# A change to a kernel

A Trainium2 kernel in Tile for eight cores. Each change is traced through the code before it is run; then its result is given, and at the end why.

## The inputs

From the reference program:

~~~python
D_MODEL = 2048
BATCH = 1
SEQ = 512
DEPTH = 1
HG_HEADS = 8
HG_HEAD_DIM = 128
HG_WIDTH = HG_HEADS * HG_HEAD_DIM
ML_HEADS = 4
ML_QK_DIM = 128
ML_V_DIM = 256
ML_QK_WIDTH = ML_HEADS * ML_QK_DIM
ML_V_WIDTH = ML_HEADS * ML_V_DIM
ML_CONV = 4
CHUNK = 64
D_FF = 5632
FFN_CONV = 3
EPS = 1e-6
SPLIT_SIZES = (HG_WIDTH, HG_WIDTH, HG_WIDTH, HG_WIDTH, 2 * ML_QK_WIDTH, ML_V_WIDTH, ML_V_WIDTH, ML_HEADS, ML_HEADS, D_MODEL, D_MODEL)
IN_WIDTH = sum(SPLIT_SIZES)
FG_OFFSET = sum(SPLIT_SIZES[:8])
kernel_name = "hybrid_hgrn2_mlstm_convffn_block"
_drawn_inputs = setup_float32
def setup_float32(seed: int = 0) -> dict:
    key = jax.random.key(0)
    ks = jax.random.split(key, 24)
    f32 = jnp.float32
    def nrm(k, shape, scale):
        return jax.random.normal(k, shape, f32) * scale
    def gains(k, shape):
        return 1.0 + nrm(k, shape, 0.05)
    b_in = nrm(ks[6], (DEPTH, IN_WIDTH), 0.02)
    b_in = b_in.at[:, FG_OFFSET:FG_OFFSET + ML_HEADS].add(jnp.linspace(3.0, 6.0, ML_HEADS, dtype=f32))
    return {
        "x": nrm(ks[0], (BATCH, SEQ, D_MODEL), 1.0),
        "norm_mix_pre": gains(ks[1], (DEPTH, D_MODEL)),
        "norm_mix_post": gains(ks[2], (DEPTH, D_MODEL)),
        "norm_ffn_pre": gains(ks[3], (DEPTH, D_MODEL)),
        "norm_ffn_post": gains(ks[4], (DEPTH, D_MODEL)),
        "w_in": nrm(ks[5], (DEPTH, D_MODEL, IN_WIDTH), D_MODEL ** -0.5),
        "b_in": b_in,
        "hg_lb_logits": nrm(ks[7], (DEPTH + 1, HG_WIDTH), 0.1),
        "hg_norm": gains(ks[8], (DEPTH, HG_WIDTH)),
        "ml_conv_w": nrm(ks[9], (DEPTH, ML_CONV, 2 * ML_QK_WIDTH), ML_CONV ** -0.5),
        "ml_conv_b": nrm(ks[10], (DEPTH, 2 * ML_QK_WIDTH), 0.02),
        "ml_norm": gains(ks[11], (DEPTH, ML_V_WIDTH)),
        "w_up_a": nrm(ks[12], (DEPTH, HG_WIDTH, D_MODEL), HG_WIDTH ** -0.5),
        "w_up_b": nrm(ks[13], (DEPTH, ML_V_WIDTH, D_MODEL), ML_V_WIDTH ** -0.5),
        "w_out": nrm(ks[14], (DEPTH, D_MODEL, D_MODEL), D_MODEL ** -0.5),
        "ffn_w_gate": nrm(ks[15], (DEPTH, D_MODEL, D_FF), D_MODEL ** -0.5),
        "ffn_w_up": nrm(ks[16], (DEPTH, D_MODEL, D_FF), D_MODEL ** -0.5),
        "ffn_conv_w": nrm(ks[17], (DEPTH, FFN_CONV, D_FF), FFN_CONV ** -0.5),
        "ffn_conv_b": nrm(ks[18], (DEPTH, D_FF), 0.02),
        "ffn_w_down": nrm(ks[19], (DEPTH, D_FF, D_MODEL), D_FF ** -0.5),
    }
def setup_float32(seed=0):
    import zlib
    import numpy as np
    out = dict(_drawn_inputs(seed))
    spreads = {}
    factors = {'hg_lb_logits': 6.629, 'ml_conv_b': 6.63, 'ffn_conv_b': 4.901}
    for name, (base, spread) in spreads.items():
        noise = np.random.default_rng([zlib.crc32(name.encode()), seed]).standard_normal(out[name].shape)
        drawn = base * np.exp(spread * noise) if base else spread * noise
        out[name] = __import__('jax').numpy.asarray(drawn.astype(out[name].dtype))
    for name, factor in factors.items():
        out[name] = (out[name] * factor).astype(out[name].dtype)
    return out
def setup_inputs():
    return {k: jnp.asarray(v).astype(jnp.bfloat16) for k, v in setup_float32(0).items()}
~~~

## The kernel

This version passes the check below. Parts that the changes do not touch are left out, as marked.

~~~python
import numpy as np
from concourse import bass, mybir
BF = mybir.dt.bfloat16
F32 = mybir.dt.float32
ALU = mybir.AluOpType
ACT = mybir.ActivationFunctionType
AX = mybir.AxisListType
ALL = ("core_a", "core_b", "hbm")
EPS = 1e-6
D = 2048
T = 512
H = 256
K1 = 1024
def input_shard_spec():
    return {
        "norm_mix_post": (None, ALL),
        "norm_ffn_pre": (None, ALL),
        "norm_ffn_post": (None, ALL),
        "hg_lb_logits": (None, ALL),
        "hg_norm": (None, ALL),
        "ml_norm": (None, ALL),
        "w_up_a": (None, None, ALL),
# ... lines 23 to 30 left out
def _tables():
    i = np.arange(128)
    le = (i[:, None] <= i[None, :])
    maskbig = np.where(le, 0.0, 1e4)
    hgmask = (le & (i[:, None] // 64 == i[None, :] // 64)).astype(np.float64)
    sel = np.zeros((8, 16))
    for r in range(8):
        sel[r, 0:8] = (np.arange(8) // 2 == r // 2)
        sel[r, 8:12] = (np.arange(4) == r // 2)
        sel[r, 12:16] = (np.arange(4) == r // 2)
    big = np.concatenate([le.astype(np.float64), maskbig, hgmask], axis=1)
    return np.eye(128, dtype=np.float32), big.astype(np.float32), sel.astype(np.float32)
def kernel(tc, ins, outs):
    nc = tc.nc
    V, S, PE, G, SP = nc.vector, nc.scalar, nc.tensor, nc.gpsimd, nc.sync
# ... lines 46 to 49 left out
    sel_d = nc.inline_tensor(sel_np, name="tab_sel")
    x_d = ins["x"][0]
    win = ins["w_in"][0].rearrange("(k p) n -> p k n", p=128)
    bin_ = ins["b_in"][0]
    GROUPS = [list(range(8))]
    with (
        tc.sbuf_pool(name="P", bufs=1) as P,
        tc.sbuf_pool(name="C", bufs=1) as C,
        tc.psum_pool(name="ps", bufs=4) as PS,
        tc.manual_schedule(),
    ):
        def at(off_k, shape, dt, name):
            return P.tile(shape, dt, name=name, offset=int(off_k * K1))
        def region(lo, hi):
            pos = [lo * K1]
            def alloc(shape, dt, name):
                n = int(np.prod(shape[1:])) * (4 if dt == F32 else 2)
                t = P.tile(shape, dt, name=name, offset=int(pos[0]))
                pos[0] += -(-n // 32) * 32
                assert pos[0] <= hi * K1, name
                return t
            return alloc
        xt = [at(4 * j, [128, D], BF, f"x{j}") for j in range(4)]
        Wiv = at(16, [128, 16, 264], BF, "Wiv")
        Wqk = at(24.5, [128, 16, 128], BF, "Wqk")
        Wf = at(28.5, [128, 16, 128], BF, "Wf")
        Wq = at(32.5, [128, 16, 128], BF, "Wq")
        Wga = at(40, [128, 16, 256], BF, "Wga")
        Wog = at(48, [128, 16, 256], BF, "Wog")
        Wgb = at(56, [128, 16, 256], BF, "Wgb")
        hT = at(64, [128, 2, 16, H], BF, "hT")
        qkrec = at(80, [128, 8, T], BF, "qkrec")
        Wfu = at(88.5, [128, 16, 640], BF, "Wfu")
        yrec = at(111, [128, 8, 2, T], BF, "yrec")
        Wua = at(127, [128, 8, 256], BF, "Wua")
        Wub = at(131, [128, 8, 256], BF, "Wub")
        mrec = at(135, [128, 8, 2, T], BF, "mrec")
        u_a = at(160, [128, 8, 2, H], BF, "u_a")
        junk = at(152, [128, D], BF, "junk")
        xo = at(108.5, [128, 4, 256], BF, "xo")
        sgf = at(152, [128, T], F32, "sgf")
        kk = at(154, [128, T], F32, "kk")
        expb = at(168, [128, T], F32, "expb")
        Mbc = at(170, [128, T], F32, "Mbc")
        Dt = at(172, [128, 4, 128], F32, "Dt")
        hn = at(174, [128, 4, 128], F32, "hn")
        bcum = at(170, [128, T], F32, "bcum")
        expn = at(158, [128, T], F32, "expn")
        RX = region(0, 16)
        RU = region(176, 190.6)
        RV = region(36.5, 40)
        ident_f = C.tile([128, 128], F32, name="ident_f")
        big = C.tile([128, 384], F32, name="big")
        tri, maskbig = big[:, 0:128], big[:, 128:256]
        ident = C.tile([128, 128], BF, name="ident")
        ones_bf = C.tile([128, 128], BF, name="ones_bf")
        hgmask = C.tile([128, 128], mybir.dt.uint16, name="hgmask")
        ones_f = C.tile([128, 128], F32, name="ones_f")
        mhalf = C.tile([128, 8], F32, name="mhalf")
        epsc = C.tile([128, 1], F32, name="epsc")
        sel = C.tile([128, 16], F32, name="sel")
        prow1 = C.tile([38, 128], BF, name="prow1")
        prowf = at(172, [4, 704], BF, "prowf")
        pf = C.tile([128, 80], F32, name="pf")
        bivb = C.tile([128, 520], BF, name="bivb")
        g3b = C.tile([128, 256], BF, name="g3b")
        ld = lambda dst, src: SP.dma_start(out=dst, in_=src)
        XS = 1280
        for j in range(2):
            ld(xt[j][:, 0:XS], x_d[j * 128:(j + 1) * 128, 0:XS])
            ld(xt[j][:, XS:], x_d[j * 128:(j + 1) * 128, XS:])
        b1 = ins["b_in"][0:1, :]
        pid = SP.partition_id()
        head = pid // 2
        qkoff = (pid // 2) * 128 + (pid % 2) * 512
        paced = []
        hold = []
        uop = []
        def big_ld(dst, src, depth=2):
            i = SP.dma_start(out=dst, in_=src)
            for o in paced[-depth:][:1] * (len(paced) >= depth) + hold:
                tc.add_manual_dep(i.ins, o.ins.name,
                                  mybir.DependencyInfo(mybir.DependencyClass.Sync, mybir.DependencyReason.DATA))
            hold.clear()
            paced.append(i)
        wcol = lambda dst, off, n: ld(dst, win[:, :, bass.ds(off, n)])
        kview = lambda n, lo, hi: ins[n][0].rearrange("(k p) n -> p k n", p=128)[:, :, lo:hi]
        S.dma_start(out=ident_f[:], in_=id_d[:, :])
        S.dma_start(out=prow1[0:16, :], in_=ins["norm_mix_pre"][0].rearrange("(k p) -> k p", p=128))
        for c in range(0, 16, 4):
            ld(Wga[:, c:c + 4, :], win[:, c:c + 4, bass.ds(pid * 256 + 7176, 256)])
        ld(xt[2][:], x_d[256:384, :])
        ld(xt[3][:], x_d[384:512, :])
        bg = bin_[7176:11272].rearrange("(m r p) -> m r p", m=2, p=128)
        for m in range(2):
            ld(prow1[22 + 2 * m:24 + 2 * m, :], bg[m, bass.ds(pid * 2, 2), :])
        ld(prow1[20:21, :], b1[:, bass.ds(qkoff + 4096, 128)])
        ld(prow1[21:22, :], ins["ml_conv_b"][0:1, bass.ds(qkoff, 128)])
        ld(prow1[26:30, :], ins["ml_conv_w"][0][:, bass.ds(qkoff, 128)])
        b4 = bin_[0:4096].rearrange("(m h p) -> m h p", m=4, p=128)
        ld(prow1[16:20, :], b4[:, bass.ds(pid, 1), :].rearrange("m o p -> m (o p)"))
        wcol(Wqk[:], qkoff + 4096, 128)
        ld(prow1[30:32, :], ins["hg_lb_logits"][:, :])
        ld(prow1[32:33, :], ins["hg_norm"][:, :])
        ld(prow1[33:34, :], ins["ml_norm"][:, :])
        ld(prow1[34:36, :], ins["norm_mix_post"][0].rearrange("(b p) -> b p", p=128))
        ld(prow1[36:38, :], ins["norm_ffn_pre"][0].rearrange("(b p) -> b p", p=128))
        wcol(Wf[:], pid * 128 + 1024, 128)
        ld(prowf[0:3, :], ins["ffn_conv_w"][0])
        ld(prowf[3:4, :], ins["ffn_conv_b"][0:1, :])
        ld(bivb[:, 0:128], b1[:, bass.ds(pid * 128 + 2048, 128)].broadcast_to([128, 128]))
        wcol(Wiv[:, :, 0:128], pid * 128 + 2048, 128)
        ld(bivb[:, 128:256], b1[:, bass.ds(pid * 128 + 5120, 128)].broadcast_to([128, 128]))
        ld(bivb[:, 256:264], b1[:, 7168:7176].broadcast_to([128, 8]))
        ld(Wiv[:, :, 256:264], win[:, :, 7168:7176])
        wcol(Wiv[:, :, 128:256], pid * 128 + 5120, 128)
        wcol(Wq[:], pid * 128, 128)
        ld(sel[:], sel_d[bass.ds(pid, 1), :].broadcast_to([128, 16]))
        ld(big[:], big_d[:, :])
        wcol(Wog[:, :, 0:128], pid * 128 + 6144, 128)
        ld(bivb[:, 264:392], b1[:, bass.ds(pid * 128 + 6144, 128)].broadcast_to([128, 128]))
        ld(bivb[:, 392:520], b1[:, bass.ds(pid * 128 + 3072, 128)].broadcast_to([128, 128]))
        wcol(Wog[:, :, 128:256], pid * 128 + 3072, 128)
        ld(xo[:], x_d.rearrange("(j p) d -> p j d", p=128)[:, :, bass.ds(pid * 256, 256)])
        ld(g3b[:], ins["norm_ffn_post"][0:1, :].broadcast_to([128, 256]))
        V.memset(ones_bf[:], 1.0)
        V.memset(ones_f[:], 1.0)
        V.memset(mhalf[:], -0.5)
        V.memset(epsc[:], EPS)
        V.tensor_copy(ident[:], ident_f[:])
        def rsq(dst, src, n, scale):
            V.tensor_scalar(dst, src, scale, EPS, ALU.mult, ALU.add)
            G.tensor_tensor(out=dst, in0=dst, in1=mhalf[:, 0:n], op=ALU.pow)
        nsem = [0]
        def send(cc, dst, src):
            sem = cc.sems[nsem[0]]
            nsem[0] += 1
            inc = cc.remote_dma_broadcast_einops(dst, src, remote_sem=sem, repeat="R p f -> S p R f")
            cc.wait_inc(sem, inc, acquire=[dst])
        hsl = [slice(0, H), slice(H, T)]
        ssr = [C.tile([128, 8, 2], F32, name=f"ssr{i}") for i in range(2)]
        strec = [C.tile([128, 8, 6], F32, name=f"strec{i}") for i in range(2)]
        hqb = C.tile([128, 1], F32, name="hqb")
        ssx = C.tile([128, 4], F32, name="ssx")
        sga = C.tile([128, 2, T], BF, name="sga")
        sgb = C.tile([128, 2, T], BF, name="sgb")
        xoT = C.tile([128, 2, T], BF, name="xoT")
        uu = [u_a, None]
        W1 = region(0, 16)
        def mm16(p, W, c0, n0, n1, k0=0, k1=16):
            for k in range(k0, k1):
                if n1 - n0 == T:
                    PE.matmul(p[:].rearrange("p (h t) -> p h t", h=2), W[:, k, c0:c0 + 128], hT[:, :, k, :],
                              start=(k == 0), stop=(k == 15))
                else:
                    PE.matmul(p[:], W[:, k, c0:c0 + 128], hT[:, n0 // H, k, :], start=(k == 0), stop=(k == 15))
        def h_tok(j, k):
            return hT[:, j // 2, k, (j % 2) * 128:(j % 2) * 128 + 128]
        def proj(W, c0, n0, n1, tag="mm"):
            p = PS.tile([128, n1 - n0], F32, name="pp", tag=tag)
            mm16(p, W, c0, n0, n1)
            return p
        def gate_half(W, dst, col, hh, blocks):
            for b in blocks:
                p = proj(W, b * 128, hh * H, (hh + 1) * H)
                S.activation(dst[:, b, hsl[hh]], p[:], ACT.Sigmoid, bias=pf[:, col + b:col + b + 1])
        qab = {}
        def up_part(hh, b):
            sl = hsl[hh]
            qa = PS.tile([128, H], F32, name="qa", tag="mm")
            for r in range(8):
                PE.matmul(qa[:], Wua[:, r, b * 128:(b + 1) * 128], yrec[:, r, 0, sl], start=(r == 0), stop=(r == 7))
            qb = PS.tile([128, H], F32, name="qb", tag="mm")
            for r in range(8):
                PE.matmul(qb[:], Wub[:, r, b * 128:(b + 1) * 128], yrec[:, r, 1, sl], start=(r == 0), stop=(r == 7))
            qab[hh, b] = qa, qb
        def up_merge(cc, hh, b):
            sl = hsl[hh]
            qa, qb = qab[hh, b]
            i = 2 * hh + b
            V.tensor_tensor(m1[b][:], qa[:], sga[:, b, sl], ALU.mult)
            V.tensor_tensor(m2[b][:], qb[:], sgb[:, b, sl], ALU.mult)
            V.tensor_tensor(mg[i][:], m1[b][:], m2[b][:], ALU.add)
            send(cc, mrec[:, :, b, sl], mg[i][:])
        def wout_half(cc, hh, blocks=(0, 1)):
            sl = hsl[hh]
            for b in blocks:
                p = PS.tile([128, H], F32, name="pmo", tag="mm")
                for i in range(16):
                    bb, r = i // 8, i % 8
                    PE.matmul(p[:], Wout[:, 2 * r + bb, b * 128:(b + 1) * 128], mrec[:, r, bb, sl],
                              start=(i == 0), stop=(i == 15))
                g1c = pf[:, 34 + b:35 + b]
                V.tensor_scalar(mo1[:, b, sl], p[:], g1c, None, ALU.mult)
                S.activation(sqs[b][:, 0, :], p[:], ACT.Square)
                V.tensor_tensor(sqs[b][:, 1, :], mo1[:, b, sl], xoT[:, b, sl], ALU.mult)
                V.tensor_tensor(sqs[b][:, 2, :], mo1[:, b, sl], mo1[:, b, sl], ALU.mult)
        def wout_stats(cc, hh):
            pst = PS.tile([128, 6], F32, name="pst", tag="ra", bufs=2)
            for jj in range(2):
                for s in (0, 2, 1):
                    for b in range(2):
                        PE.matmul(pst[:, jj * 3 + s:jj * 3 + s + 1], sqs[b][:, s, jj * 128:(jj + 1) * 128],
                                  ones_bf[:, 0:1], start=(b == 0), stop=(b == 1))
            V.tensor_copy(stt[hh][:], pst[:])
            send(cc, strec[hh][:], stt[hh][:])
        def stats(hh):
            h2 = slice(2 * hh, 2 * hh + 2)
            V.tensor_reduce(st6[:], strec[hh][:].rearrange("p r s -> p s r"), AX.X, ALU.add)
            s3 = st6[:].rearrange("p (j s) -> p j s", s=3)
            rsq(r1[:, h2], s3[:, :, 0], 2, 1.0 / D)
            diags(r1, dg1, hh)
            bcast(dg1, r1b, hh)
            V.tensor_tensor(t2[:], s3[:, :, 2], r1[:, h2], ALU.mult)
            V.scalar_tensor_tensor(t2[:], s3[:, :, 1], 2.0, t2[:], ALU.mult, ALU.add)
            V.tensor_tensor(t2[:], t2[:], r1[:, h2], ALU.mult)
            V.tensor_tensor(t2[:], t2[:], ssx[:, h2], ALU.add)
            rsq(r2[:, h2], t2[:], 2, 1.0 / D)
        def diags(rc, dg, hh):
            for jj in range(2):
                c = rc[:, 2 * hh + jj:2 * hh + jj + 1]
                V.tensor_scalar(dg[jj][:], ident_f[:], c, None, ALU.mult)
                if len(dg) == 4:
                    V.scalar_tensor_tensor(dg[2 + jj][:], ident_f[:], c, dg[jj][:], ALU.mult, ALU.subtract)
        def bcast(dg, rb, hh):
            pb = PS.tile([128, 2, 128], F32, name="pb", tag="ra", bufs=2)
            n = len(dg)
            for jj in range(2):
                for i in range(jj, n, 2):
                    PE.matmul(pb[:, jj, :], ones_bf[:], dg[i][:], start=(i == jj), stop=(i >= n - 2))
            S.copy(rb[:, hsl[hh]], pb[:].rearrange("p j t -> p (j t)"))
        def make_u(cc, hh):
            sl = hsl[hh]
            for b in range(2):
                V.tensor_tensor(x2T[:, b, sl], mo1[:, b, sl], r1b[:, sl], ALU.mult)
                V.tensor_tensor(x2T[:, b, sl], x2T[:, b, sl], xoT[:, b, sl], ALU.add)
                uop.append(V.tensor_scalar(us[hh][:, b, :], x2T[:, b, sl], pf[:, 36 + b:37 + b], None, ALU.mult))
                send(cc, uu[hh][:, :, b, :], us[hh][:, b, :])
        with tc.collective(
            replica_groups=GROUPS,
            shared_outs=[qkrec[:], yrec[:], mrec[:], ssr[0][:], ssr[1][:], u_a[:], strec[0][:]],
            sems=15,
        ) as cc:
            warm = PS.tile([128, 128], F32, name="warm", tag="ro", bufs=2)
            def keep_warm(n):
                for _ in range(n):
                    PE.matmul(warm[:], ones_bf[:], ones_bf[:], start=True, stop=True)
            ssp = C.tile([128, 8], F32, name="ssp")
            sspd = C.tile([128, 2], F32, name="sspd")
            rx = C.tile([128, 4], F32, name="rx")
            diag = [C.tile([128, 128], BF, name=f"diag{j}") for j in range(4)]
            dg1 = diag[0:2]
            cj = lambda t, j: t[:, j:j + 1]
            def xss(j, n=1152):
                S.activation(junk[:, 0:n], xt[j][:, 0:n], ACT.Square, accum_out=cj(ssp, 2 * j))
                V.scalar_tensor_tensor(junk[:, n:], xt[j][:, n:], 1.0, xt[j][:, n:], ALU.mult, ALU.mult,
                                       accum_out=cj(ssp, 2 * j + 1))
            def xrs(j):
                V.tensor_scalar(sspd[:], ssp[:, 2 * j:2 * j + 2], 1.0 / D, EPS, ALU.mult, ALU.add, accum_out=cj(rx, j))
                G.tensor_tensor(out=cj(rx, j), in0=cj(rx, j), in1=mhalf[:, 0:1], op=ALU.pow)
            def xdiag(j):
                V.tensor_scalar(diag[j][:], ident[:], cj(rx, j), None, ALU.mult)
            rbx = at(151, [128, T], BF, "rbx")
            def xev(dst, src, k, eng):
                if eng == "a":
                    S.activation(dst, src, ACT.Copy, scale=pf[:, k:k + 1])
                else:
                    V.tensor_scalar(dst, src, pf[:, k:k + 1], None, ALU.mult)
            def xtr0(k):
                pt = PS.tile([128, H], BF, name="pt", tag=("ra", "ro")[k % 2], bufs=2)
                for j in range(2):
                    PE.transpose(pt[:, j * 128:(j + 1) * 128], xt[j][:, k * 128:(k + 1) * 128], ident[:])
                xev(hT[:, 0, k, :], pt[:], k, "va"[k % 2])
            def xtr1(j, i):
                pt = PS.tile([128, 2, 128], BF, name="pt", tag=("ra", "ro")[i % 2], bufs=2)
                for c in range(2):
                    k = 2 * i + c
                    PE.transpose(pt[:, c, :], xt[j][:, k * 128:(k + 1) * 128], ident[:])
                for c in range(2):
                    xev(h_tok(j, 2 * i + c), pt[:, c, :], 2 * i + c, "vavvavva"[i])
            def xrb(hh):
                pb = PS.tile([128, H], F32, name="pb", tag="ra", bufs=2)
                for jj in range(2):
                    PE.matmul(pb[:, jj * 128:(jj + 1) * 128], ones_bf[:], diag[2 * hh + jj][:], start=True, stop=True)
                V.tensor_copy(rbx[:, hsl[hh]], pb[:])
            def hscale(hh, c):
                v = hT[:, hh, 4 * c:4 * c + 4, :]
                V.tensor_tensor(v, v, rbx[:, hsl[hh]].rearrange("p (o t) -> p o t", o=1).broadcast_to([128, 4, H]), ALU.mult)
            def ga_evac(p, b, hh):
                V.tensor_tensor(p[:], p[:], rbx[:, hsl[hh]], ALU.mult)
                S.activation(sga[:, b, hsl[hh]], p[:], ACT.Sigmoid, bias=pf[:, 22 + b:23 + b])
            keep_warm(30)
            xss(0, XS)
            pfp = PS.tile([128, 72], BF, name="pfp", tag="ro", bufs=2)
            PE.transpose(pfp[:, 0:16], prow1[0:16, :], ident[0:16, 0:16])
            V.tensor_copy(pf[:, 0:16], pfp[:, 0:16])
            keep_warm(6)
            pga = [PS.tile([128, H], F32, name="pga", tag="mm") for _ in range(2)]
            LAG = 8
            for k in range(16 + LAG):
                if k < 16:
                    xtr0(k)
                if k >= LAG:
                    q = k - LAG
                    for b in range(2):
                        mm16(pga[b], Wga, b * 128, 0, H, q, q + 1)
                if k == 12:
                    xrs(0)
                    xss(1, XS)
                    xrs(1)
                if k == 15:
                    xdiag(0)
                    xdiag(1)
                if k == LAG + 10:
                    xrb(0)
                    hscale(0, 0)
                    hscale(0, 1)
            for i in range(8):
                xtr1(2, i)
            hscale(0, 2)
            hscale(0, 3)
            xss(2)
            xrs(2)
            pfp2 = PS.tile([128, 72], BF, name="pfp2", tag="ro", bufs=2)
            PE.transpose(pfp2[:, 0:38], prow1[:], ident[0:38, 0:38])
            V.tensor_copy(pf[:, 16:38], pfp2[:, 16:38])
            xdiag(2)
            pgb0 = PS.tile([128, H], F32, name="pga", tag="mm")
            for i in range(10):
                if i < 8:
                    xtr1(3, i)
                if i >= 2:
                    mm16(pgb0, Wga, 0, H, T, 2 * i - 4, 2 * i - 2)
            xss(3)
            xrs(3)
            xdiag(3)
            for b in range(2):
                ga_evac(pga[b], b, 0)
            pqk = PS.tile([128, T], F32, name="pqk", tag="mm")
            for k in range(16):
                PE.matmul(pqk[:, 0:H], Wqk[:, k, :], hT[:, 0, k, :], start=(k == 0), stop=(k == 15))
                if k == 8:
                    xrb(1)
            for c in range(4):
                hscale(1, c)
            ga_evac(pgb0, 0, 1)
            sspv = ssp[:].rearrange("p (j s) -> p j s", s=2)
            V.tensor_tensor(ssx[:], sspv[:, :, 0], sspv[:, :, 1], ALU.add)
            V.tensor_tensor(pf[:, 38:40], pf[:, 34:36], pf[:, 36:38], ALU.mult)
            V.tensor_scalar(hqb[:], pf[:, 16:17], 0.5, None, ALU.mult)
            uq = RX([128, 3 + T], BF, "uq")
            acq = RX([128, T], F32, "acq")
            sgc = RX([128, T], BF, "sgc")
            qk1 = RX([128, T], BF, "qk1")
            qkT = RX([128, 2, T], BF, "qkT")
            G.memset(uq[:, 0:3], 0.0)
            reset = RU([128, T], BF, "reset")
# ... lines 407 to 419 left out
            S.activation(uq[:, 3:], p[:], ACT.Identity, bias=pf[:, 20:21])
            V.tensor_scalar(acq[:], uq[:, 3:], pf[:, 29:30], pf[:, 21:22], ALU.mult, ALU.add)
            for j in range(3):
                V.scalar_tensor_tensor(acq[:], uq[:, j:j + T], pf[:, 26 + j:27 + j], acq[:], ALU.mult, ALU.add)
            S.activation(sgc[:], acq[:], ACT.Sigmoid)
            V.tensor_tensor(qk1[:], acq[:], sgc[:], ALU.mult)
            send(cc, qkrec[:], qk1[:])
            SP.dma_start(out=qkT[:], in_=qkrec[:, bass.ds(head * 2, 2), :])
            big_ld(Wgb[:], win[:, :, bass.ds(pid * 256 + 9224, 256)])
            big_ld(Wua[:], kview("w_up_a", 0, 256))
            big_ld(Wub[:], kview("w_up_b", 0, 256))
            qT, kT = qkT[:, 0, :], qkT[:, 1, :]
            lbc = C.tile([128, 3], F32, name="lbc")
            dl = C.tile([128, 1], F32, name="dl")
# ... lines 434 to 437 left out
            g8 = C.tile([128, 4, 8], F32, name="g8")
            gt = C.tile([128, 4, 2], F32, name="gt")
# ... lines 440 to 445 left out
            def iv_mm(j, k0=0, k1=16):
                if k0 == 0:
                    piv[j] = PS.tile([128, 264], F32, name="piv", tag="mm")
                p = piv[j]
                for k in range(k0, k1):
                    PE.matmul(p[:], h_tok(j, k), Wiv[:, k, :], start=(k == 0), stop=(k == 15))
            def iv_evac(j):
                V.tensor_tensor(iv[:, j, 0:256], piv[j][:, 0:256], bivb[:, 0:256], ALU.add)
            def g8_evac(j):
                V.tensor_tensor(g8[:, j, :], piv[j][:, 256:264], bivb[:, 256:264], ALU.add)
            p = proj(Wf, 0, 0, T)
            S.activation(sgf[:], p[:], ACT.Sigmoid, bias=pf[:, 17:18])
            V.tensor_scalar(kk[:], sgf[:], lbc[:, 2:3], lbc[:, 1:2], ALU.mult, ALU.add)
            S.activation(sgf[:], sgf[:], ACT.Ln, scale=lbc[:, 1:2], bias=lbc[:, 0:1])
            V.tensor_tensor_scan(bcum[:], reset[:], sgf[:], 0.0, ALU.mult, ALU.add)
            S.activation(expn[:], bcum[:], ACT.Exp, scale=-1.0)
            S.activation(expb[:], bcum[:], ACT.Exp)
            iv_mm(0)
            pff = PS.tile([128, 24], BF, name="pff", tag="ro", bufs=2)
            for i in range(6):
                w = 128 if i < 5 else 64
                PE.transpose(pff[0:w, 4 * i:4 * i + 4], prowf[:, i * 128:i * 128 + w], ident[0:4, 0:4])
            g8_evac(0)
            iv_evac(0)
# ... lines 470 to 473 left out
            V.tensor_tensor(ke[:], ki[:].rearrange("p (n c) -> p n c", c=64),
                            ebv[:, :, 63:64].broadcast_to([128, 8, 64]), ALU.mult)
            V.tensor_copy(hgmask[:], big[:, 256:384])
            g8_evac(1)
            iv_evac(1)
            g1 = C.tile([128, 4], F32, name="g1")
            lnw = C.tile([128, 1], F32, name="lnw")
            ebase = C.tile([128, 4], F32, name="ebase")
# ... lines 482 to 490 left out
            pk = PS.tile([128, 4, 128], BF, name="pk", tag="ro", bufs=2)
            for i in range(4):
                PE.transpose(pk[:, i, :], kef[:, i * 128:(i + 1) * 128], ident[:])
            S.copy(kz[0:64, :, 0, :], pk[0:64])
            S.copy(kz[64:128, :, 1, :], pk[64:128])
            iv_mm(3, 7, 16)
            g8_evac(3)
            lf = C.tile([128, 4], F32, name="lf")
            lfc = C.tile([128, 5], F32, name="lfc")
            V.memset(lfc[:, 0:1], 0.0)
            Bc = C.tile([128, 4], F32, name="Bc")
            ac = C.tile([128, 4], F32, name="ac")
            em = C.tile([128, 4], F32, name="em")
            lnc = C.tile([128, 1], F32, name="lnc")
            V.memset(lnc[:], 0.5 * float(np.log(128.0)))
            V.tensor_tensor(g8[:], g8[:], sel[:, 8:16].rearrange("p (o h) -> p o h", o=1).broadcast_to([128, 4, 8]),
                            ALU.mult)
            V.tensor_reduce(gt[:], g8[:].rearrange("p j (g h) -> p j g h", h=4), AX.X, ALU.add)
            igv, fgv = gt[:, :, 0], gt[:, :, 1]
            V.scalar_tensor_tensor(g1[:], fgv, -1.0, fgv, ALU.mult, ALU.min)
            G.tensor_tensor(out=g1[:], in0=ebase[:], in1=g1[:], op=ALU.pow)
            S.activation(g1[:], g1[:], ACT.Ln, bias=ones_f[:, 0:1])
            iv_evac(3)
            pq = PS.tile([128, T], F32, name="pq", tag="mm")
            mm16(pq, Wq, 0, 0, T, 0, 4)
            pkv = [PS.tile([128, 4, 128], F32, name=f"pkv{i}", tag=("ro", "ra")[i], bufs=2) for i in range(2)]
            def kv_mm(n):
                PE.matmul(pkv[n // 4][:, n % 4, :], kz[:, n // 2, n % 2, :], iv[:, n // 2, 0:128], start=True, stop=True)
            Sb = RU([128, 7, 128], BF, "Sb")
            Sf = RU([128, 2, 128], F32, "Sf")
            def state(n):
                p = pkv[n // 4][:, n % 4, :]
                if n == 0:
                    V.tensor_copy(Sf[:, 1, :], p)
                else:
                    V.scalar_tensor_tensor(Sf[:, (n + 1) % 2, :], Sf[:, n % 2, :], ebv[:, n, 63:64], p,
                                           ALU.mult, ALU.add)
                G.tensor_copy(Sb[:, n, :], Sf[:, (n + 1) % 2, :])
            pog = []
            og_at = [0, 0]
            def og(n):
                for _ in range(n):
                    j, k = og_at
                    if j == 4:
                        return
                    if k == 0:
                        pog.append(PS.tile([128, 256], F32, name="pog", tag="mm"))
                    PE.matmul(pog[j][:], h_tok(j, k), Wog[:, k, :], start=(k == 0), stop=(k == 15))
                    og_at[1] += 1
                    if og_at[1] == 16:
                        og_at[0], og_at[1] = j + 1, 0
            ogs = RU([128, 4, 256], BF, "ogs")
            th = P.tile([128, 4, 256], BF, name="th", offset=1056)
            def og_evac(j):
                V.tensor_tensor(ogs[:, j, :], pog[j][:], bivb[:, 264:520], ALU.add)
                S.activation(th[:, j, :], ogs[:, j, :], ACT.Tanh, scale=0.5)
            for n in range(7):
                kv_mm(n)
            mm16(pq, Wq, 0, 0, T, 4, 8)
            state(0)
            state(1)
            V.scalar_tensor_tensor(lf[:], fgv, 0.0, g1[:], ALU.min, ALU.subtract)
            V.tensor_tensor_scan(lfc[:, 1:5], ones_f[:, 0:4], lf[:], 0.0, ALU.mult, ALU.add)
            pB = PS.tile([128, 4], F32, name="pB", tag="ro", bufs=2)
            PE.matmul(pB[:], tri, lf[:], start=True, stop=False)
            PE.matmul(pB[:], ones_f[:], lfc[:, 0:4], start=False, stop=True)
            for n in range(2, 4):
                state(n)
            V.tensor_tensor(ac[:], igv, pB[:], ALU.subtract)
            V.tensor_copy(Bc[:], pB[:])
            for n in range(4, 7):
                state(n)
            mm16(pq, Wq, 0, 0, T, 8, 12)
            pa = PS.tile([128, T], F32, name="pa", tag="ra", bufs=2)
            for j in range(4):
                PE.matmul(pa[:, j * 128:(j + 1) * 128], ac[:, j:j + 1].broadcast_to([128, 128]), ident_f[:],
                          start=True, stop=True)
            V.tensor_tensor_scan(Mbc[:], ones_f[:, 0:1].broadcast_to([128, T]), pa[:], 0.0, ALU.mult, ALU.max)
            mm16(pq, Wq, 0, 0, T, 12, 16)
            Wfg = at(16, [128, 16, 640], BF, "Wfg")
            def wf_ld(W, n, e):
                for c in range(0, 16, 4):
                    big_ld(W[:, c:c + 4, e], kview(n, 0, 640)[:, c:c + 4, e])
            wfg2 = lambda: wf_ld(Wfg, "ffn_w_gate", slice(256, 640))
            wf_ld(Wfu, "ffn_w_up", slice(0, 256))
            wf_ld(Wfg, "ffn_w_gate", slice(0, 256))
            wf_ld(Wfu, "ffn_w_up", slice(256, 640))
            S.activation(thq[:], pq[:], ACT.Tanh, scale=0.5, bias=hqb[:])
            psT = PS.tile([128, 4, 128], F32, name="psT", tag="ro", bufs=2)
            for j in range(4):
                sl = slice(j * 128, (j + 1) * 128)
                PE.matmul(psT[:, j, :], kT[:, sl], qT[:, sl], start=True, stop=True)
            pk2 = PS.tile([128, 3, 128], BF, name="pk2", tag="ro", bufs=2)
            for j in range(3):
                PE.transpose(pk2[:, j, :], kT[:, j * 128:(j + 1) * 128], ident[:])
            ss4 = C.tile([128, 4], F32, name="ss4")
            jk = RX([128, 128], BF, "jk")
            po = {}
            def hg_out(hh):
                po[hh] = p = PS.tile([128, 2, 128], F32, name="po", tag="ra", bufs=2)
                for jj in range(2):
                    j = 2 * hh + jj
                    PE.matmul(p[:, jj, :], at_sb[:, j, :], iv[:, j, 0:128], start=True, stop=False)
                    if j:
                        PE.matmul(p[:, jj, :], qz[:, j, 0, :], Sb[:, 2 * j - 1, :], start=False, stop=False)
                    PE.matmul(p[:, jj, :], qz[:, j, 1, :], Sb[:, 2 * j, :], start=False, stop=True)
                for jj in range(2):
                    S.activation(jk[:], p[:, jj, :], ACT.Square, accum_out=ss4[:, 2 * hh + jj:2 * hh + jj + 1])
            Db = RU([128, 4, 128], BF, "Db")
            gb = RV([128, 3, 128], BF, "gb")
# ... lines 601 to 605 left out
            e5 = C.tile([128, 5], F32, name="e5")
            Mend = Mbc[:].rearrange("p (j t) -> p j t", t=128)[:, :, 127]
            def dts(hh):
                for j in (2 * hh, 2 * hh + 1):
                    Mj = Mbc[:, j * 128:(j + 1) * 128]
                    V.scalar_tensor_tensor(Dt[:, j, :], Mj, ac[:, j:j + 1], maskbig, ALU.subtract, ALU.max)
                S.activation(Db[:, 2 * hh:2 * hh + 2, :], Dt[:, 2 * hh:2 * hh + 2, :], ACT.Exp, scale=-1.0)
            def pms(hh):
                h2 = slice(2 * hh, 2 * hh + 2)
                V.tensor_tensor(Pm[:, h2, :], psT[:, h2, :], Db[:, h2, :], ALU.mult)
            def gbe(j):
                S.activation(gb[:, j, :], Mbc[:, 128 * j + 128:128 * j + 256], ACT.Exp, scale=-1.0,
                             bias=Mbc[:, 128 * j + 127:128 * j + 128])
# ... lines 619 to 625 left out
            qe = RX([128, T], BF, "qe")
            V.scalar_tensor_tensor(qe[:], pq[:], pf[:, 16:17], expb[:], ALU.add, ALU.mult)
            pms(0)
            V.tensor_tensor(qp[:, 0, :], qT[:, 128:256], gb[:, 0, :], ALU.mult)
# ... lines 630 to 633 left out
            pc = PS.tile([128, 3, 129], F32, name="pc", tag="mm")
# ... lines 635 to 638 left out
            pM = PS.tile([128, 4], F32, name="pM", tag="ro", bufs=2)
# ... lines 640 to 644 left out
            pat = PS.tile([128, 4, 128], F32, name="pat", tag="ra", bufs=2)
# ... lines 646 to 655 left out
            SQ = 0.5 * 128.0 ** -0.5
            ssl = C.tile([128, 4], F32, name="ssl")
            den = C.tile([128, 4], F32, name="den")
            rden = C.tile([128, 4], F32, name="rden")
            sst = C.tile([128, 8, 2], F32, name="sst")
            ssum = C.tile([128, 2], F32, name="ssum")
            rdb = C.tile([128, 4], F32, name="rdb")
            rda = C.tile([128, 4], F32, name="rda")
            ybt = P.tile([128, 4, 128], BF, name="ybt", offset=3104)
            yg = RX([128, 4, 128], BF, "yg")
            ya = P.tile([128, T], BF, name="ya", offset=4128)
            yb = RX([128, T], BF, "yb")
            dga = [P.tile([128, 128], BF, name=f"dga{j}", offset=int(K1 * (168 + j / 4))) for j in range(4)]
            dgb = [P.tile([128, 128], BF, name=f"dgb{j}", offset=int(K1 * (169 + j / 4))) for j in range(4)]
            pns = {}
            def ml_mm(hh):
                pns[hh] = pn = PS.tile([128, 2, 129], F32, name="pn", tag="mm")
                for j in (2 * hh, 2 * hh + 1):
                    jj = j - 2 * hh
                    PE.matmul(pn[:, jj, :], Pm[:, j, :], iv[:, j, 128:257], start=True, stop=(j == 0))
                    if j:
                        PE.matmul(pn[:, jj, :], qp[:, j - 1, :], Cb[:, j - 1, :], start=False, stop=True)
            def ml_out(hh):
                pn = pns[hh]
                h2 = slice(2 * hh, 2 * hh + 2)
                V.scalar_tensor_tensor(den[:, h2], pn[:, :, 128], -1.0, em[:, h2], ALU.mult, ALU.max)
                V.tensor_tensor(den[:, h2], den[:, h2], pn[:, :, 128], ALU.max)
                V.reciprocal(rden[:, h2], den[:, h2])
                for j in (2 * hh, 2 * hh + 1):
                    V.tensor_scalar(hn[:, j, :], pn[:, j - 2 * hh, 0:128], rden[:, j:j + 1], None, ALU.mult)
                    S.activation(jk[:], hn[:, j, :], ACT.Square, accum_out=ssl[:, j:j + 1])
                send(cc, ssr[hh][:], ssl[:, h2])
            def hg_norm(hh):
                h2 = slice(2 * hh, 2 * hh + 2)
                rsq(rda[:, h2], ss4[:, h2], 2, SQ * SQ / 128)
                V.scalar_tensor_tensor(ogs[:, h2, 128:256], th[:, h2, 128:256], 1.0, ogs[:, h2, 128:256], ALU.add, ALU.mult)
                V.tensor_tensor(yg[:, h2, :], po[hh][:], ogs[:, h2, 128:256], ALU.mult)
                for j in (2 * hh, 2 * hh + 1):
                    V.tensor_scalar(dga[j][:], ident[:], rda[:, j:j + 1], None, ALU.mult)
            def ml_norm(hh):
                h2 = slice(2 * hh, 2 * hh + 2)
                V.scalar_tensor_tensor(ybt[:, h2, :], th[:, h2, 0:128], 1.0, hn[:, h2, :], ALU.add, ALU.mult)
                V.tensor_tensor(sst[:], ssr[hh][:], sel[:, 0:8].rearrange("p (r o) -> p r o", o=1).broadcast_to([128, 8, 2]),
                                ALU.mult)
                V.tensor_reduce(ssum[:], sst[:].rearrange("p r s -> p s r"), AX.X, ALU.add)
                rsq(rdb[:, h2], ssum[:], 2, 1.0 / 256)
            def ml_diag(hh):
                for j in (2 * hh, 2 * hh + 1):
                    V.tensor_scalar(dgb[j][:], ident[:], rdb[:, j:j + 1], None, ALU.mult)
            def y_send(hh, which):
                src, dg, dst, gain, sc = ((yg, dga, ya, 32, 0.5 * SQ), (ybt, dgb, yb, 33, 0.5))[which]
                py = PS.tile([128, H], F32, name="py", tag="ro", bufs=2)
                for jj in range(2):
                    PE.matmul(py[:, jj * 128:(jj + 1) * 128], src[:, 2 * hh + jj, :], dg[2 * hh + jj][:], start=True, stop=True)
                V.tensor_scalar(dst[:, hsl[hh]], py[:], pf[:, gain:gain + 1], sc, ALU.mult, ALU.mult)
                send(cc, yrec[:, :, which, hsl[hh]], dst[:, hsl[hh]])
# ... lines 712 to 727 left out
            pgb = [PS.tile([128, H], F32, name="pgb", tag="mm") for _ in range(2)]
# ... lines 729 to 748 left out
            stt = [C.tile([128, 6], F32, name=f"stt{i}") for i in range(2)]
            r1 = C.tile([128, 4], F32, name="r1")
            r2 = C.tile([128, 4], F32, name="r2")
            t2 = C.tile([128, 2], F32, name="t2")
            st6 = C.tile([128, 6], F32, name="st6")
# ... lines 754 to 765 left out
            pg1 = PS.tile([128, H], F32, name="pp", tag="mm")
            mm16(pg1, Wga, 128, H, T, 0, 8)
            for b in range(2):
                px = PS.tile([128, T], BF, name="px", tag="ra", bufs=2)
# ... lines 770 to 777 left out
            pgb = [PS.tile([128, H], F32, name="pgb", tag="mm") for _ in range(2)]
# ... lines 779 to 818 left out
        gp = [C.tile([128, 2 + H], BF, name=f"gp{i}") for i in range(2)]
        halo = C.tile([128, 6, 2], BF, name="halo")
        def ffn_mm(W, c0, hh, p=None, i0=0, i1=16):
            p = p or PS.tile([128, H], F32, name="pf", tag="mm")
            for i in range(i0, i1):
                b, r = i // 8, i % 8
                PE.matmul(p[:], W[:, 2 * r + b, c0:c0 + 128], uu[hh][:, r, b, :], start=(i == 0), stop=(i == 15))
            return p
        def ffn_evac(cc, i, hh, pg, pu):
# ... lines 828 to 832 left out
            P_ = slice(0, 128 if i < 5 else 64)
            O_ = P_ if i < 5 else slice(64, 128)
# ... lines 835 to 846 left out
        def ffn_block(cc, i, hh):
            if i < 5:
                pg = ffn_mm(Wfg, i * 128, hh)
                pu = ffn_mm(Wfu, i * 128, hh)
            else:
                pg = pu = ffn_mm(Wtl, 0, hh)
            ffn_evac(cc, i, hh, pg, pu)
        def tails(hh):
            for m in range(4):
                S.copy(arec[0:64, 2 * m, 5, hsl[hh]], arec[64:128, 2 * m + 1, 5, hsl[hh]])
        nsem[0] = 0
        with tc.collective(replica_groups=GROUPS, shared_outs=[uu[1][:], strec[1][:], arec[:], x2r[:]], sems=16) as cc:
# ... lines 859 to 883 left out
            for b in range(2):
                px = PS.tile([128, 4, 128], BF, name="px2", tag="ra", bufs=2)
# ... lines 886 to 895 left out
        fst = C.tile([128, 8, 2], F32, name="fst")
        nsem[0] = 0
        with tc.collective(replica_groups=GROUPS, shared_outs=[t[:] for t in frec] + [fst[:]], sems=6) as cc:
# ... lines 899 to 903 left out
            s3 = C.tile([128, 16], F32, name="s3")
            r3 = C.tile([128, 4], F32, name="r3")
            def down(j):
                sl = slice(j * 128, (j + 1) * 128)
                w = 256 if j < 3 else 128
                for h in range(256 // w):
                    e = slice(h * w, h * w + w)
                    p = PS.tile([128, w], F32, name="pd", tag="mm")
# ... lines 912 to 924 left out
            def final_r(j):
                st = frec[j][:, :, 128:129] if j < 3 else fst[:]
                ns = 1 if j < 3 else 2
                r = r3[:, j:j + 1]
                V.tensor_scalar(s3[:, 0:8 * ns].rearrange("p (r o) -> p r o", o=ns), st, 1.0 / D, EPS,
                                ALU.mult, ALU.add, accum_out=r)
                G.tensor_tensor(out=r, in0=r, in1=mhalf[:, 0:1], op=ALU.pow)
# ... lines 932 to 964 left out
~~~

## The check

Each version is built for the chip and then run in the instruction-level simulator with its race detector on. The run must end, and the outputs must be finite and agree with the reference within bounds. A version can fail by a data race, a semaphore race, a deadlock, NaN or inf, wrong values, a read of memory that it has not written, or a refusal by the build. The simulator fills memory that was never written with NaN and refuses most reads of bytes that still belong to an earlier tile. Tile gives a tile its slot at its first write; tiles of one tag take their slots in the order in which the code first writes them, while other ready work may be reordered; a deadlock over slots is found when the kernel is built.

## Change 1, to the kernel above

~~~diff
--- before.py
+++ after.py
@@ -86,6 +86,7 @@
         mrec = at(135, [128, 8, 2, T], BF, "mrec")
         u_a = at(160, [128, 8, 2, H], BF, "u_a")
         junk = at(152, [128, D], BF, "junk")
+        xow = at(156, [64, D], BF, "xow")
         xo = at(108.5, [128, 4, 256], BF, "xo")
         sgf = at(152, [128, T], F32, "sgf")
         kk = at(154, [128, T], F32, "kk")
@@ -138,6 +139,8 @@
         S.dma_start(out=prow1[0:16, :], in_=ins["norm_mix_pre"][0].rearrange("(k p) -> k p", p=128))
         for c in range(0, 16, 4):
             ld(Wga[:, c:c + 4, :], win[:, c:c + 4, bass.ds(pid * 256 + 7176, 256)])
+            if c == 0:
+                ld(xow[:], x_d[bass.ds(pid * 64, 64), :])
         ld(xt[2][:], x_d[256:384, :])
         ld(xt[3][:], x_d[384:512, :])
         bg = bin_[7176:11272].rearrange("(m r p) -> m r p", m=2, p=128)
@@ -189,6 +192,7 @@
         hsl = [slice(0, H), slice(H, T)]
         ssr = [C.tile([128, 8, 2], F32, name=f"ssr{i}") for i in range(2)]
         strec = [C.tile([128, 8, 6], F32, name=f"strec{i}") for i in range(2)]
+        rxr = C.tile([64, 8, 2], F32, name="rxr")
         hqb = C.tile([128, 1], F32, name="hqb")
         ssx = C.tile([128, 4], F32, name="ssx")
         sga = C.tile([128, 2, T], BF, name="sga")
@@ -287,28 +291,26 @@
                 send(cc, uu[hh][:, :, b, :], us[hh][:, b, :])
         with tc.collective(
             replica_groups=GROUPS,
-            shared_outs=[qkrec[:], yrec[:], mrec[:], ssr[0][:], ssr[1][:], u_a[:], strec[0][:]],
-            sems=15,
+            shared_outs=[qkrec[:], yrec[:], mrec[:], ssr[0][:], ssr[1][:], u_a[:], strec[0][:], rxr[:]],
+            sems=16,
         ) as cc:
             warm = PS.tile([128, 128], F32, name="warm", tag="ro", bufs=2)
             def keep_warm(n):
                 for _ in range(n):
                     PE.matmul(warm[:], ones_bf[:], ones_bf[:], start=True, stop=True)
-            ssp = C.tile([128, 8], F32, name="ssp")
-            sspd = C.tile([128, 2], F32, name="sspd")
-            rx = C.tile([128, 4], F32, name="rx")
-            diag = [C.tile([128, 128], BF, name=f"diag{j}") for j in range(4)]
-            dg1 = diag[0:2]
-            cj = lambda t, j: t[:, j:j + 1]
-            def xss(j, n=1152):
-                S.activation(junk[:, 0:n], xt[j][:, 0:n], ACT.Square, accum_out=cj(ssp, 2 * j))
-                V.scalar_tensor_tensor(junk[:, n:], xt[j][:, n:], 1.0, xt[j][:, n:], ALU.mult, ALU.mult,
-                                       accum_out=cj(ssp, 2 * j + 1))
-            def xrs(j):
-                V.tensor_scalar(sspd[:], ssp[:, 2 * j:2 * j + 2], 1.0 / D, EPS, ALU.mult, ALU.add, accum_out=cj(rx, j))
-                G.tensor_tensor(out=cj(rx, j), in0=cj(rx, j), in1=mhalf[:, 0:1], op=ALU.pow)
-            def xdiag(j):
-                V.tensor_scalar(diag[j][:], ident[:], cj(rx, j), None, ALU.mult)
+            ssp = C.tile([64, 2], F32, name="ssp")
+            sspd = C.tile([64, 2], F32, name="sspd")
+            rx2 = C.tile([64, 2], F32, name="rx2")
+            dgx = at(174, [64, 8, 64], BF, "dgx")
+            dg1 = [C.tile([128, 128], BF, name=f"dg1{j}") for j in range(2)]
+            def xnorm():
+                S.activation(junk[0:64, 0:1152], xow[:, 0:1152], ACT.Square, accum_out=ssp[:, 0:1])
+                V.scalar_tensor_tensor(junk[0:64, 1152:], xow[:, 1152:], 1.0, xow[:, 1152:], ALU.mult, ALU.mult,
+                                       accum_out=ssp[:, 1:2])
+                V.tensor_scalar(sspd[:], ssp[:], 1.0 / D, EPS, ALU.mult, ALU.add, accum_out=rx2[:, 0:1])
+                V.tensor_tensor(rx2[:, 1:2], ssp[:, 0:1], ssp[:, 1:2], ALU.add)
+                G.tensor_tensor(out=rx2[:, 0:1], in0=rx2[:, 0:1], in1=mhalf[0:64, 0:1], op=ALU.pow)
+                send(cc, rxr[:], rx2[:])
             rbx = at(151, [128, T], BF, "rbx")
             def xev(dst, src, k, eng):
                 if eng == "a":
@@ -326,12 +328,13 @@
                     k = 2 * i + c
                     PE.transpose(pt[:, c, :], xt[j][:, k * 128:(k + 1) * 128], ident[:])
                 for c in range(2):
-                    xev(h_tok(j, 2 * i + c), pt[:, c, :], 2 * i + c, "vavvavva"[i])
-            def xrb(hh):
-                pb = PS.tile([128, H], F32, name="pb", tag="ra", bufs=2)
-                for jj in range(2):
-                    PE.matmul(pb[:, jj * 128:(jj + 1) * 128], ones_bf[:], diag[2 * hh + jj][:], start=True, stop=True)
-                V.tensor_copy(rbx[:, hsl[hh]], pb[:])
+                    xev(h_tok(j, 2 * i + c), pt[:, c, :], 2 * i + c, "avaavaav"[i])
+            def xrb():
+                V.tensor_tensor(dgx[:], ident[0:64, 0:64].rearrange("p (o t) -> p o t", o=1).broadcast_to([64, 8, 64]),
+                                rxr[:, :, 0:1].broadcast_to([64, 8, 64]), ALU.mult)
+                pb = PS.tile([128, T], F32, name="pb", tag="ra", bufs=2)
+                PE.matmul(pb[:], ones_bf[0:64, :], dgx[:].rearrange("p r t -> p (r t)"), start=True, stop=True)
+                S.copy(rbx[:], pb[:])
             def hscale(hh, c):
                 v = hT[:, hh, 4 * c:4 * c + 4, :]
                 V.tensor_tensor(v, v, rbx[:, hsl[hh]].rearrange("p (o t) -> p o t", o=1).broadcast_to([128, 4, H]), ALU.mult)
@@ -339,7 +342,6 @@
                 V.tensor_tensor(p[:], p[:], rbx[:, hsl[hh]], ALU.mult)
                 S.activation(sga[:, b, hsl[hh]], p[:], ACT.Sigmoid, bias=pf[:, 22 + b:23 + b])
             keep_warm(30)
-            xss(0, XS)
             pfp = PS.tile([128, 72], BF, name="pfp", tag="ro", bufs=2)
             PE.transpose(pfp[:, 0:16], prow1[0:16, :], ident[0:16, 0:16])
             V.tensor_copy(pf[:, 0:16], pfp[:, 0:16])
@@ -349,52 +351,38 @@
             for k in range(16 + LAG):
                 if k < 16:
                     xtr0(k)
+                if k == 10:
+                    xnorm()
                 if k >= LAG:
                     q = k - LAG
                     for b in range(2):
                         mm16(pga[b], Wga, b * 128, 0, H, q, q + 1)
-                if k == 12:
-                    xrs(0)
-                    xss(1, XS)
-                    xrs(1)
-                if k == 15:
-                    xdiag(0)
-                    xdiag(1)
-                if k == LAG + 10:
-                    xrb(0)
-                    hscale(0, 0)
-                    hscale(0, 1)
             for i in range(8):
                 xtr1(2, i)
-            hscale(0, 2)
-            hscale(0, 3)
-            xss(2)
-            xrs(2)
             pfp2 = PS.tile([128, 72], BF, name="pfp2", tag="ro", bufs=2)
             PE.transpose(pfp2[:, 0:38], prow1[:], ident[0:38, 0:38])
             V.tensor_copy(pf[:, 16:38], pfp2[:, 16:38])
-            xdiag(2)
             pgb0 = PS.tile([128, H], F32, name="pga", tag="mm")
-            for i in range(10):
+            for i in range(12):
                 if i < 8:
                     xtr1(3, i)
-                if i >= 2:
-                    mm16(pgb0, Wga, 0, H, T, 2 * i - 4, 2 * i - 2)
-            xss(3)
-            xrs(3)
-            xdiag(3)
-            for b in range(2):
-                ga_evac(pga[b], b, 0)
+                if i >= 4:
+                    mm16(pgb0, Wga, 0, H, T, 2 * i - 8, 2 * i - 6)
+                if i == 7:
+                    xrb()
+            for c in range(4):
+                hscale(0, c)
             pqk = PS.tile([128, T], F32, name="pqk", tag="mm")
             for k in range(16):
                 PE.matmul(pqk[:, 0:H], Wqk[:, k, :], hT[:, 0, k, :], start=(k == 0), stop=(k == 15))
-                if k == 8:
-                    xrb(1)
             for c in range(4):
                 hscale(1, c)
+            for b in range(2):
+                ga_evac(pga[b], b, 0)
             ga_evac(pgb0, 0, 1)
-            sspv = ssp[:].rearrange("p (j s) -> p j s", s=2)
-            V.tensor_tensor(ssx[:], sspv[:, :, 0], sspv[:, :, 1], ALU.add)
+            for j in range(4):
+                for p in range(2):
+                    G.tensor_copy(ssx[64 * p:64 * p + 64, j:j + 1], rxr[:, 2 * j + p, 1:2])
             V.tensor_tensor(pf[:, 38:40], pf[:, 34:36], pf[:, 36:38], ALU.mult)
             V.tensor_scalar(hqb[:], pf[:, 16:17], 0.5, None, ALU.mult)
             uq = RX([128, 3 + T], BF, "uq")
~~~

### Trace

1. The hunks, in order.
- `xow = at(156, [64, D], BF, "xow")`: new P tile, 4096 bytes, 156–160 KiB.
- `ld(xow[:], x_d[bass.ds(pid * 64, 64), :])`: new SP load after the first `Wga` quarter.
- `rxr` [64, 8, 2] F32 in C, 64 bytes per partition.
- `shared_outs` gains `rxr[:]`; `sems` goes from 15 to 16.
- `ssp`, `sspd`, `rx`, `diag`, `cj`, `xss`, `xrs`, `xdiag` go or shrink; `rx2`, `dgx` (174 KiB), a separate `dg1`, and `xnorm` with a `send` arrive.
- The `xtr1` engine string becomes "avaavaav"; `xrb` becomes one product into a [128, T] bank of tag "ra".
- `xss(0, XS)` goes; `xnorm()` is placed at k == 10.
- In the k loop and after it, all early `xrs`, `xdiag`, `xrb`, `hscale` go; the `pgb0` loop has 12 trips; `hscale` and `ga_evac` move.
- `ssx` is now filled by eight `G.tensor_copy` from `rxr`.

2. Space at 156–160 KiB. `junk` is 2048 × 2 = 4096 bytes, 152–156, so `xow` starts where it ends. `kk` is 154–156, `u_a` begins at 160. `expn = at(158, ...)` covers 158–160 and does overlap. Its first write is `S.activation(expn[:], bcum[:], ...)`, after the `Wf` projection. The readers of `xow` are the Square and the `scalar_tensor_tensor` in `xnorm`. `expn` follows from `bcum`, from `proj(Wf, 0, 0, T)`, from `hT` scaled by `rbx`, which needs `rxr` after `xnorm` on every core. The overlap is ordered by data alone. Tiles in left-out lines may lie at 156–158; they come after `xnorm` in the code.

3. `dgx` is 8 × 64 × 2 = 1024 bytes at 174–175. `prowf` is 704 × 2 = 1408 bytes from 172, ending at 173.375. `Dt` ends at 174. `hn` covers 174–176, and its first write is in `ml_out`, long after the `xrb` product. `RU` begins at 176. No printed remote destination touches this range. In C, four 256-byte `diag` tiles become two `dg1`, so C shrinks; no sum is needed.

4. Who writes `xow`? The dynamic row slice has 64 rows; pid 0 takes rows 0–63, pid 3 takes 192–255, pid 7 takes 448–511. `x_d` is read to row 512 by `ld(xt[3][:], x_d[384:512, :])` on each core, so the slice is in bounds. `pid` is set before the load. The reads use `xow[:, 0:1152]` and `xow[:, 1152:]`, all 64 partitions, all written.

5. `xnorm` operands. The Square sums into `ssp[:, 0:1]`, V into `ssp[:, 1:2]`: both F32 accumulators. `tensor_scalar` then yields mean plus EPS in `rx2[:, 0:1]`, the same arithmetic as the removed `xrs`. V writes `rx2[:, 1:2]` as the raw sum; G raises column 0 to −0.5 with `mhalf[0:64, 0:1]`. The `send` reads `rx2[:]`, both columns, after both writers. GpSimd touches only SBUF. V's two inputs start at partition 0 in each case; the Trainium skill warns of two SBUF inputs in different quadrants, which does not arise here.

6. The send. `repeat="R p f -> S p R f"` with source [64, 2] and destination [64, 8, 2] matches the form of `send(cc, ssr[hh][:], ssl[:, h2])`, with 64 partitions for 128. Does anything demand 128? The Trainium skill says a DMA's engine count divides the slowest dimension, and 64 gives 16. `rx2` is not rewritten, so the source is safe. Semaphore count: rxr 1, qkrec 1, ssr 2, yrec 4, mrec 4, strec 1, u 2, which is 15. The old total is 14 against `sems=15`: one spare, or one send in left-out lines; 15 or 16 fits within 16 either way. Each send takes its own `cc.sems[nsem[0]]`, so no two arrivals share a semaphore. The second collective already takes 16.

7. Could the wait for peers deadlock? Every core reaches `xnorm` with only local loads behind it, then waits. On V, the `dgx` product stands after `xtr1(3, 7)`, while the V and G work of `xnorm` stands at k == 10. On PE, the `xrb` product stands after the trip i == 7. On S, `S.copy(rbx[:], pb[:])` follows the evacuations of its own queue. No send waits on an instruction behind `xrb`. The queue is acyclic.

8. Values of `xrb`. `dgx[q, r, t]` is ident[q, t] × `rxr[q, r, 0]`; the ones product sums 64 rows, so `pb[:, 64r + t]` is `rxr[t, r, 0]`. Rank r normalised row 64r + t. Column 0 is rank 0 row 0, column 200 is rank 3 row 8, column 511 is rank 7 row 63. All match token order. Output is 512 F32 columns, one 2 KiB bank, legal. The stationary `ones_bf[0:64, :]` and moving `dgx` both start at partition 0. Rounding to BF happens in the diagonal as in the removed `diag`.

9. `rxr` read by two engines: V in `xrb`, G in the `ssx` copies. `cc.wait_inc(sem, inc, acquire=[dst])` names the destination, so a read of `rxr` follows the acquisition through tracked dependencies; G's copies also stand behind it in code order.

10. `ssx` mapping. Token j·128 + 64p + q is rank 2j + p, row q, which is what `rxr[:, 2 * j + p, 1:2]` gives. j=0,p=0 uses rank 0; j=1,p=1 uses rank 3; j=3,p=1 uses rank 7. All 128 × 4 entries are written before `stats`. For p = 1 input starts at partition 0 and output at 64 on GpSimd. Is that legal? The Trainium skill says core k owns its 16 partitions for ordinary work, and does not say whether an input and output may start apart. The starts are quadrant starts and the span of 64 fits. `S.copy(arec[0:64...], arec[64:128...])` shifts by 64 on ScalarE, which is not proof for GpSimd. This remains a residual doubt.

11. Scaled or unscaled `hT`? `pga` ends at k = 23 (q = 15) on unscaled half 0. The `pgb0` loop gives i = 4 chunks 0–1, i = 7 chunks 6–7, i = 11 chunks 14–15: all 16, with start at k 0 and stop at 15, unscaled half 1. Chunk pair i − 4 was evacuated four trips before. `hscale(0, c)` follows, then `pqk` reads scaled half 0; `hscale(1, c)` follows `pgb0` by tracked WAR. `ga_evac` applies `rbx` to the three unscaled sums once. No half is scaled twice or missed.

12. PSUM slots. Tag "mm" has four: `pga` ×2, `pgb0`, `pqk`, all alive together, exactly four. The moved `ga_evac` calls release three and need only `rbx` and `pf`, none of which waits on a fifth tile. `pf[:, 16:38]` is written before them. The next printed "mm" tile is in `proj(Wf...)`, later in the code. Tag "ra": `xtr1(3, 4)`, `xtr1(3, 6)`, then `pb`, which waits for the first of these to be evacuated, an op already queued. "avaavaav" has eight letters for i up to 7.

13. Names removed. `dg1` stays, of length 2, so `diags` takes the short branch. `sspv`, `rx`, `diag`, `cj` have no printed use left. Lines 754–765, left out, could name one; the printed lines show none.

14. Weighing. No access is unordered, no wait unmet, each token index checks out at first, middle and last rank. The riskiest new access is the read of `rxr` fed by eight cores; `cc.wait_inc(sem, inc, acquire=[dst])` closes it with its own semaphore. The remaining doubt is the partition shift of the GpSimd copies, a possible refusal. The forecast is that the version passes.

Verdict before the run: it passes the check (chance of passing: 83 in 100).

### Result

The version passed the check.

## Why change 1 passed

A near version deadlocked:

~~~text
concourse.bass_interp.DeadlockException: Deadlock detected!
Tile dgx_216 (needed by I-456, InstTensorTensor from kernel.py::333) is waiting for a slot of tag 'offset=153600 bytes=1024 bufs=1 align_bytes=32' of pool 'P' (bufs=1); live tiles on the bytes of that tag's free slots: mrec_122.
If tiles on the same bytes must be live at the same time, give one of them other bytes, for example with offset= or a larger ring window.
Core 0, ins I-458, InstMatmult from kernel.py::336 deadlocked waiting for instruction I-456, InstTensorTensor from kernel.py::333 to complete in instruction I-458
[cut]
~~~

From that version to this one:

~~~diff
--- before.py
+++ after.py
@@ -302,5 +302,5 @@
             sspd = C.tile([64, 2], F32, name="sspd")
             rx2 = C.tile([64, 2], F32, name="rx2")
-            dgx = at(150, [64, 8, 64], BF, "dgx")
+            dgx = at(174, [64, 8, 64], BF, "dgx")
             dg1 = [C.tile([128, 128], BF, name=f"dg1{j}") for j in range(2)]
             def xnorm():
~~~

The easiest place to break was the byte range of `dgx`. `mrec = at(135, [128, 8, 2, T], BF, "mrec")` takes 8 × 2 × 512 × 2 = 16384 bytes, so it covers 135 to 151 KiB. It stands in `shared_outs`, and the message shows it already live when `xrb` runs. The near version's `dgx = at(150, ...)` needs 1024 bytes from 153600, which is 150 to 151 KiB: the last KiB of `mrec`.

The message names the chain. `dgx_216`, needed by I-456, waits for a slot while `mrec_122` is live, and matmul I-458 waits for I-456. That product fills `rbx`, which scales `hT`. The later reads of `mrec` in `wout_half` depend on that scaling, so likely `mrec` could never be released first.

`dgx = at(174, [64, 8, 64], BF, "dgx")` covers 174 to 175 KiB. `prowf` ends at 173.375, `Dt` at 174 and `u_a` at 168, and `RU` starts at 176. Of the printed tiles, only `hn` shares those bytes, and its first write in `ml_out` comes after the `xrb` matmul has read `dgx`.

The deciding rule is from the message: a tile waits for its slot while another tile on the same bytes is live. The code supplies the addresses.

On a chip. No chip run of this version is shown, and a pass in the simulator leaves that open.

The trace in hindsight. The forecast was right. Step 3 decided it: it laid `dgx` at 174–175 beside `prowf`, `Dt`, `hn` and `RU`, and stated that no printed remote destination touches the range. It did not write out the end of `mrec`, 151, where the near version fails.

Step 7 is wrong in two places, though its conclusion stands. No core waits for the count at `xnorm`: `cc.wait_inc` by default only announces the count and itself holds no engine; the later reads of `rxr`, in `xrb` and the `ssx` copies, wait for it. And later sends do wait on work behind `xrb`, as the send of `qk1` into `qkrec` does; what keeps the order free of a cycle is that the send of `rx2` does not.

The result settles, for the checker, step 10's doubt about GpSimd copies from partition 0 to 64, and step 6's claim that the sends fit within 16 semaphores, though not their exact number. Steps 6 and 13 leaned on left-out lines, and step 2 took those lines to hold only later tiles. Step 14 ranked the `rxr` read as riskiest; the near version's run shows the slot of `dgx` was at least as fragile.

To carry over. When a scratch tile with a fixed offset is added inside a collective, compute its byte range against every tile in `shared_outs`, which can be live from early on. A shared tile that is live on the same bytes, and whose release depends on the scratch tile's own result, deadlocks the build.
